# Entry statistics folded into one running sum, and earlier splitting of the third weight slab at FFN and QKV entries

A Trainium2 kernel in raw Bass, reviewed for correctness before it was run.

## The reference

~~~python
import jax, jax.numpy as jnp
from jax import lax
import numpy as np
D_MODEL = 1024
BATCH = 1
SEQ = 512
DEPTH = 2
N_MIXERS = 3
N_A = len(range(0, DEPTH, N_MIXERS))
N_B = len(range(1, DEPTH, N_MIXERS))
N_C = len(range(2, DEPTH, N_MIXERS))
N_SUBLAYERS = 3
N_MOD = 3
CONV_WIDTH = 31
N_HEADS = 16
HEAD_DIM = D_MODEL // N_HEADS
Q_BLOCK = 128
POOL_WINDOWS = (2, 4, 8, 16)
POOL_GROUPS = len(POOL_WINDOWS)
POOL_GROUP_DIM = D_MODEL // POOL_GROUPS
D_FF = ((8 * D_MODEL // 3 + 127) // 128) * 128
EPS = 1e-6
kernel_name = "hybrid_conv_stickbreak_pool_macaron"
def _bc(v, ndim):
    return v.reshape((1,) * (ndim - v.ndim) + v.shape)
def rms_norm(x, g):
    xf = x.astype(jnp.float32)
    y = xf * lax.rsqrt(jnp.mean(xf * xf, axis=-1, keepdims=True) + EPS)
    return (y * _bc(g.astype(jnp.float32), x.ndim)).astype(x.dtype)
def layer_norm(x, g, b):
    xf = x.astype(jnp.float32)
    mu = jnp.mean(xf, axis=-1, keepdims=True)
    var = jnp.mean(jnp.square(xf - mu), axis=-1, keepdims=True)
    y = (xf - mu) * lax.rsqrt(var + EPS)
    y = y * _bc(g.astype(jnp.float32), x.ndim) + _bc(b.astype(jnp.float32), x.ndim)
    return y.astype(x.dtype)
def modulate(x, g, shift, scale):
    return rms_norm(x, g) * (1 + scale[:, None, :]) + shift[:, None, :]
def swiglu(h, w1, w3, w2):
    return (jax.nn.silu(h @ w1) * (h @ w3)) @ w2
def conformer_conv(h, w_in, b_in, dw, dw_b, ln_g, ln_b, w_out, b_out):
    u = jax.nn.glu(h @ w_in + _bc(b_in, 3), axis=-1)
    v = lax.conv_general_dilated(
        u, dw[:, None, :].astype(u.dtype), window_strides=(1,),
        padding=[(CONV_WIDTH - 1, 0)],
        dimension_numbers=("NWC", "WIO", "NWC"),
        feature_group_count=D_MODEL) + _bc(dw_b, 3)
    v = jax.nn.silu(layer_norm(v, ln_g, ln_b))
    return v @ w_out + _bc(b_out, 3)
def stick_breaking_attention(h, w_qkv, q_g, k_g, w_o):
    B, S, _ = h.shape
    qkv = h @ w_qkv
    q, k, v = jnp.split(qkv, 3, axis=-1)
    to_heads = lambda t: t.reshape(B, S, N_HEADS, HEAD_DIM).transpose(0, 2, 1, 3)
    q = rms_norm(to_heads(q), q_g)
    k = rms_norm(to_heads(k), k_g)
    qf = q.astype(jnp.float32) * (HEAD_DIM ** -0.5)
    kf = k.astype(jnp.float32)
    vf = to_heads(v).astype(jnp.float32)
    nb = S // Q_BLOCK
    q_blocks = qf.reshape(B, N_HEADS, nb, Q_BLOCK, HEAD_DIM).transpose(2, 0, 1, 3, 4)
    key_pos = jnp.arange(S)
    def block(args):
        qb, bi = args
        z = jnp.einsum('bhqd,bhkd->bhqk', qb, kf)
        t = bi * Q_BLOCK + jnp.arange(Q_BLOCK)
        mask = (key_pos[None, :] < t[:, None])[None, None]
        neg_log_keep = jnp.where(mask, jax.nn.softplus(z), 0.0)
        rcs = lax.cumsum(neg_log_keep, axis=3, reverse=True)
        suffix = jnp.concatenate([rcs[..., 1:], jnp.zeros_like(rcs[..., :1])], axis=-1)
        a = jnp.where(mask, jnp.exp(jax.nn.log_sigmoid(z) - suffix), 0.0)
        return jnp.einsum('bhqk,bhkd->bhqd', a, vf)
    o = lax.map(block, (q_blocks, jnp.arange(nb)))
    o = o.transpose(1, 0, 3, 2, 4).reshape(B, S, D_MODEL).astype(h.dtype)
    return o @ w_o
def multiscale_pool(h, p_w, p_b, p_scale):
    B, S, _ = h.shape
    hf = h.astype(jnp.float32)
    cs0 = jnp.concatenate([jnp.zeros((B, 1, D_MODEL), jnp.float32), lax.cumsum(hf, axis=1)], axis=1)
    t = jnp.arange(S)
    diffs = []
    for g, w in enumerate(POOL_WINDOWS):
        sl = slice(g * POOL_GROUP_DIM, (g + 1) * POOL_GROUP_DIM)
        c_g = cs0[:, :, sl]
        lag = jnp.concatenate([jnp.zeros((B, w - 1, POOL_GROUP_DIM), jnp.float32), c_g[:, :S + 1 - w]], axis=1)
        cnt = jnp.minimum(t + 1, w).astype(jnp.float32)[None, :, None]
        diffs.append((c_g[:, 1:] - lag) / cnt - hf[:, :, sl])
    d = jnp.stack(diffs, axis=2)
    y = jnp.einsum('bsgc,gcd->bsgd', d, p_w.astype(jnp.float32)) + _bc(p_b.astype(jnp.float32), 4)
    return (y.reshape(B, S, D_MODEL) * _bc(p_scale.astype(jnp.float32), 3)).astype(h.dtype)
def setup_inputs(seed: int = 0) -> dict:
    key = jax.random.key(seed)
    ks = jax.random.split(key, 26)
    n = lambda k, shape, s: jax.random.normal(k, shape, jnp.float32) * s
    D, F, G = D_MODEL, D_FF, POOL_GROUP_DIM
    return {
        "x": n(ks[0], (BATCH, SEQ, D), 1.0),
        "c": n(ks[1], (BATCH, D), 1.0),
        "cond_w": n(ks[2], (D, D), D ** -0.5),
        "cond_b": n(ks[3], (D,), 0.02),
        "ada_w": n(ks[4], (DEPTH, D, N_SUBLAYERS * N_MOD * D), 0.1 * D ** -0.5),
        "ada_b": n(ks[5], (DEPTH, N_SUBLAYERS * N_MOD * D), 0.02),
        "norm_g": 1.0 + n(ks[6], (DEPTH, N_SUBLAYERS, D), 0.02),
        "ffn_w1": n(ks[7], (DEPTH, 2, D, F), D ** -0.5),
        "ffn_w3": n(ks[8], (DEPTH, 2, D, F), D ** -0.5),
        "ffn_w2": n(ks[9], (DEPTH, 2, F, D), F ** -0.5),
        "a_w_in": n(ks[10], (N_A, D, 2 * D), D ** -0.5),
        "a_b_in": n(ks[11], (N_A, 2 * D), 0.02),
        "a_dw": n(ks[12], (N_A, CONV_WIDTH, D), CONV_WIDTH ** -0.5),
        "a_dw_b": n(ks[13], (N_A, D), 0.02),
        "a_ln_g": 1.0 + n(ks[14], (N_A, D), 0.02),
        "a_ln_b": n(ks[15], (N_A, D), 0.02),
        "a_w_out": n(ks[16], (N_A, D, D), D ** -0.5),
        "a_b_out": n(ks[17], (N_A, D), 0.02),
        "b_w_qkv": n(ks[18], (N_B, D, 3 * D), D ** -0.5),
        "b_q_g": 1.0 + n(ks[19], (N_B, HEAD_DIM), 0.02),
        "b_k_g": 1.0 + n(ks[20], (N_B, HEAD_DIM), 0.02),
        "b_w_o": n(ks[21], (N_B, D, D), D ** -0.5),
        "p_w": n(ks[22], (N_C, POOL_GROUPS, G, G), G ** -0.5),
        "p_b": n(ks[23], (N_C, POOL_GROUPS, G), 0.02),
        "p_scale": 1.0 + n(ks[24], (N_C, D), 0.1),
    }
def reference(x, c, cond_w, cond_b, ada_w, ada_b, norm_g, ffn_w1, ffn_w3, ffn_w2,
              a_w_in, a_b_in, a_dw, a_dw_b, a_ln_g, a_ln_b, a_w_out, a_b_out,
              b_w_qkv, b_q_g, b_k_g, b_w_o, p_w, p_b, p_scale):
    B = x.shape[0]
    e = jax.nn.silu(c @ cond_w + cond_b[None, :])
    ia = ib = ic = 0
    for i in range(DEPTH):
        mod = (e @ ada_w[i] + ada_b[i][None, :]).reshape(B, N_SUBLAYERS, N_MOD, D_MODEL)
        shift, scale, gate = mod[:, :, 0], mod[:, :, 1], 1 + mod[:, :, 2]
        h = modulate(x, norm_g[i, 0], shift[:, 0], scale[:, 0])
        x = x + 0.5 * gate[:, 0][:, None, :] * swiglu(h, ffn_w1[i, 0], ffn_w3[i, 0], ffn_w2[i, 0])
        h = modulate(x, norm_g[i, 1], shift[:, 1], scale[:, 1])
        kind = i % N_MIXERS
        if kind == 0:
            y = conformer_conv(h, a_w_in[ia], a_b_in[ia], a_dw[ia], a_dw_b[ia],
                               a_ln_g[ia], a_ln_b[ia], a_w_out[ia], a_b_out[ia])
            ia += 1
        elif kind == 1:
            y = stick_breaking_attention(h, b_w_qkv[ib], b_q_g[ib], b_k_g[ib], b_w_o[ib])
            ib += 1
        else:
            y = multiscale_pool(h, p_w[ic], p_b[ic], p_scale[ic])
            ic += 1
        x = x + gate[:, 1][:, None, :] * y
        h = modulate(x, norm_g[i, 2], shift[:, 2], scale[:, 2])
        x = x + 0.5 * gate[:, 2][:, None, :] * swiglu(h, ffn_w1[i, 1], ffn_w3[i, 1], ffn_w2[i, 1])
    return x
_drawn_inputs = setup_inputs
def setup_inputs(seed=0):
    import zlib
    import numpy as np
    out = dict(_drawn_inputs(seed))
    spreads = {}
    factors = {'cond_b': 8.0,
     'a_b_in': 4.394,
     'a_ln_g': 4.194,
     'a_ln_b': 4.71,
     'a_b_out': 2.816,
     'b_q_g': 8.0,
     'b_k_g': 22.63}
    for name, (base, spread) in spreads.items():
        noise = np.random.default_rng([zlib.crc32(name.encode()), seed]).standard_normal(out[name].shape)
        drawn = base * np.exp(spread * noise) if base else spread * noise
        out[name] = __import__('jax').numpy.asarray(drawn.astype(out[name].dtype))
    for name, factor in factors.items():
        out[name] = (out[name] * factor).astype(out[name].dtype)
    return out
~~~

## The kernel before

This version passed the check below.

Parts that the change does not touch are left out, as marked.

~~~python
from contextlib import ExitStack
import numpy as np
import concourse.bass as bass
from concourse import mybir
F32 = mybir.dt.float32
F32R = mybir.dt.float32r
U32 = mybir.dt.uint32
ALU = mybir.AluOpType
ACT = mybir.ActivationFunctionType
P = 128
S = 512
D = 1024
F = 2816
KD = D // P
KF = F // P
HF = KF // 2
W = 31
PB = [5] * 6 + [6] * 2
TV = [W - 4 * b for b in PB]
PB_AT = [4 * sum(PB[:c]) for c in range(KD)]
PBM = max(PB)
PIVOT = 4
LAG = 2
CENTRED = {6: (0, 1, 2, 3, 4), 7: (5,)}
HEADS = 16
HD = D // HEADS
EPS = 1e-6
EXP_LN_SET = 6
NEG = -1.0e30
SIGNLESS = 0x7FFFFFFF
SLAB = KD * 2 * P
DOWN = HF * P
GW = 512
NFFN = 4
PIECE = [slice(512, 1280), slice(0, 512)]
QL = S + (S - P) + P + (S - 2 * P)
N_UP = [0, 50, 88, 142]
N_DOWN = [n + KF for n in N_UP]
N_CONV = N_DOWN[0] + 2 * KD
N_OUT = N_CONV + KD
N_QKV = N_DOWN[2] + 2 * KD
N_WO = N_QKV + 12
assert N_UP[1] == N_OUT + 4 and N_UP[2] == N_DOWN[1] + 2 * KD and N_UP[3] == N_WO + 4
VEC = {}
# ... lines 45 to 49 left out
NVEC = _at
START = [0, 1, 4, 5, 2, 3]
START_AT = [(0, 1), (2, 3), (4, 5), (6, 7), (8, 9), (0, 1)]
START_USE = [1, 1, 1, 1, 1, 2]
STEP0 = 1
Q_FFN = [6, 20, 31]
Q_BODIES = [11, 11, 7, 0]
Q_DOWN = 17
ENTRY = {0: 0, 1: 1, 3: 2, 4: 3, 5: 4, 6: 5}
FIRST = {0: N_UP[0], 1: N_CONV, 3: N_UP[1], 4: N_UP[2], 5: N_QKV, 6: N_UP[3]}
FFN_ENTRY = [0, 3, 4, 6]
MODS = {0: (0, 0), 1: (0, 1), 3: (0, 2), 4: (1, 0), 5: (1, 1), 6: (1, 2)}
def trunk(nc, x_in, up_in, down_in, mix_in, ada_in, vec_in, dw_in, dwb_in, con_in, ind_in, sel_in, out):
    ctx = ExitStack()
    with ctx:
        def sb(name, shape, dt=F32):
            return ctx.enter_context(nc.sbuf_tensor(name, shape, dt))
        def sem(name):
            return ctx.enter_context(nc.semaphore(name))
        x = sb("x", [P, KD, S])
        with nc.sbuf_tensor("stk0", [P, 6, S], F32R) as stk0:
            pass
        act_tmp = sb("act_tmp", [P, 2, S])
        with nc.sbuf_tensor("sq_tmp", [P, 2, S], F32) as sq_tmp:
# ... lines 74 to 97 left out
        with ExitStack() as scope:
            def ov(name, shape, dt=F32):
                return scope.enter_context(nc.sbuf_tensor(name, shape, dt))
# ... lines 101 to 152 left out
        K_HI, K_LO, Q_HI, Q_LO = range(4)
        ps = ctx.enter_context(nc.psum_tensor("ps", [P, 8, S], F32))
# ... lines 155 to 262 left out
        def vcol(name, i, n=1):
            return vec[:, VEC[name] + i:VEC[name] + i + n]
        def mod(layer, sub, which, i=0, n=KD):
            at = ((layer * 3 + sub) * 3 + which) * KD + i
            return mods[:, at:at + n]
        def f32(ap):
            return ap.bitcast(F32)
        def z_of(t, p):
            base = 3 * S * (t % 2)
            return zps[:, base + PIECE[p].start:base + PIECE[p].stop]
        def spread_bank(b):
            return down_ps[b % 2] if b < KD or b >= 14 else ps[:, 6 + b % 2, :]
        def restack(queue, c, groups):
            queue.wait_ge(u_done, c + 1)
            if c >= 3:
                queue.wait_ge(tapp_done, c - 2)
            n = S + PB[c] - 1
            for g in groups:
                for j in range(4):
                    at = TV[c] + PB[c] * j
                    queue.dma_start(u_blk[32 * j:32 * j + 32, c % 3, g, 0:n],
                                    u[32 * g:32 * g + 32, c % 2, at:at + n]).then_inc(ublk_s[c % 2], 16)
        def h_parts(m):
            return 4 * m + (4 if m > 2 else 0)
        def h_odd_parts(m):
            return 4 * m - (4 if m > 2 else 0)
        def ss_steps(m):
            return 6 * m
        def entry(m):
            return (e_hi, e_lo) if m in (3, 6) else (h_hi, h_lo)
        shift_acc = act_tmp[:, 1, 0:2 * P]
        bias_ps = ps[:, 7, 16:18]
        c_wide, e_wide = (ada_acc[:, 32 * KD * i:32 * KD * (i + 1)].rearrange("p (k r) -> p k r", r=32) for i in range(2))
        def wide(ap):
            return ap.rearrange("p (k r) -> p k r", r=1).broadcast_to((P, KD, 32))
        def bias_steps(m):
            return ENTRY[m] + 1 + (2 if m else 0)
        def qk_square(c):
            return (sq_tmp if c % 4 >= 2 else sq_qk)[:, c % 2, :]
        def t_buf(c):
            return (sq_tmp if c % 4 >= 2 else act_tmp)[:, c % 2, :]
        @block.sync
        def _(sp):
            def load(n, src, cols=SLAB):
                if n >= 2:
                    sp.wait_ge(lo_done, n - 1)
                sp.dma_start(raw[n % 2][:, 0:cols], src).then_inc(raw_s[n % 2], 16)
            def load_ada(a):
                sp.wait_ge(ada_step, 4 * a + (STEP0 - 48))
                sp.dma_start(ada_raw[:, :, :].rearrange("p k n -> p (k n)"), ada_in[a, :, :]).then_inc(ada_s, 16)
            def up_loads(j, i, ada):
                for s in range(2):
                    sp.wait_ge(lo_done, N_UP[j] + 2 * i + s + 1)
                    sp.dma_start(raw[s][:, :], up_in[KF * j + 2 * i + 2 + s, :, :]).then_inc(raw_s[s], 16)
                    if ada:
# ... lines 318 to 407 left out
            for s in range(2):
                load(N_UP[3] + s, up_in[3 * KF + s, :, :])
            ffn_loads(3)
            for d in range(KD):
                sp.wait_ge(x_done, 5 * KD + d + 1)
                sp.dma_start(out[:, d, :], x[:, d, :]).then_inc(out_s, 16)
            sp.wait_ge(out_s, 16 * KD)
        @block.gpsimd
        def _(pool):
            pool.memset(eps_col, EPS).then_inc(ones_done, 1)
            pool.memset(ones[:, :], 1.0).then_inc(ones_done, 1)
            def squares(m, c):
                if c == 0 or c == KD - 1:
                    return
                pool.wait_ge(sq_done, KD * m + c + 1)
                if c > 1:
                    pool.wait_ge(ss_step, ss_steps(m) + c - 1)
                a = sq_tmp[:, 0, :] if c == 1 else ss[:, :]
                pool.tensor_tensor(ss[:, :], a, sq_tmp[:, c % 2, :], ALU.add).then_inc(ss_step, 1)
            def h_odds(m):
                for c in range(1, KD, 2):
                    pool.wait_ge(hhi_done, KD * m + c + 1)
                    pool.tensor_tensor(h_lo[:, c, :], t_buf(c), f32(h_hi[:, c, :]), ALU.subtract) \
                        .then_inc(h_odd_done, 1)
            h_odds(0)
# ... lines 433 to 454 left out
            def distance_add(c):
                pool.wait_ge(sq_done, KD * 2 + c + 1)
                if c > 1:
                    pool.wait_ge(ss_step, ss_steps(2) + c - 1)
                a = prod[:, 0, :] if c == 1 else ss[:, :]
                pool.tensor_tensor(ss[:, :], a, prod[:, c, :], ALU.add).then_inc(ss_step, 1)
            tap_matrices(0)
            for c in range(KD):
# ... lines 463 to 488 left out
        def _(act):
            def hi(n, cols=SLAB):
                act.wait_ge(raw_s[n % 2], 16 * (n // 2 + 1))
                if n >= 2:
                    act.wait_ge(slab_done, n - 1)
                act.activation(wsp[n % 2][:, 0, 0:cols], raw[n % 2][:, 0:cols], ACT.Copy).then_inc(hi_done, 1)
            def square(m, c, src, ready, value):
                act.wait_ge(ready, value)
                if c >= 2:
                    act.wait_ge(ss_step, ss_steps(m) + max(1, c - 2))
                act.activation(sq_tmp[:, c % 2, :], src, ACT.Square).then_inc(sq_done, 1)
            def table():
                act.wait_ge(ones_done, 2)
                act.activation(st[:, 20:21], ones[:, 0:1], ACT.Sqrt)
            def root(m):
                if m == 2:
                    act.wait_ge(vec_step, 4 * m + 1)
                    act.activation(st[:, 4:8], st[:, 0:4], ACT.Sqrt).then_inc(sqrt_done, 1)
                    return
                act.wait_ge(stat_done, m + 1)
                act.activation(st[:, 4:8], row[:, 0:4], ACT.Sqrt, bias=eps_col, scale=1.0 / D) \
                    .then_inc(sqrt_done, 1)
# ... lines 511 to 514 left out
            def h_his(m, layer, sub):
                for c in range(KD):
                    act.wait_ge(t_done, KD * m + c + 1)
                    if entry(m)[0] is h_hi:
                        if c < KD - 1:
                            act.wait_ge(e_used, (KD - 1) * ENTRY[m] + c + 1)
                        else:
                            act.wait_ge(slab_done, FIRST[m] + 1)
                    shift = mod(layer, sub, 0, c, 1)
                    if c % 2:
                        act.activation(t_buf(c), t_buf(c), ACT.Identity, bias=shift).then_inc(hsum_done, 1)
                        act.wait_ge(hsum_done, h_odd_parts(m) + c // 2 + 1)
                        act.activation(h_hi[:, c, :], t_buf(c), ACT.Copy).then_inc(hhi_done, 1)
                    else:
                        act.activation(h_hi[:, c, :], t_buf(c), ACT.Identity, bias=shift).then_inc(hhi_done, 1)
                    if m == 0 and c == 3:
                        hi(N_UP[0] + 2)
            def up_step(j, i, s, split=True, first=None, turn=None):
                n = N_UP[j] + 2 * i + s
                tmp = act_tmp[:, s, :]
                if first is not None:
                    tmp = up_tmp[0]
                    act.wait_ge(u0_done, 2 * ENTRY[first] + 1)
                    act.wait_ge(bias_done, bias_steps(first))
                    act.activation(tmp, tmp, ACT.Silu, bias=b0[:, 0:1]).then_inc(silu_done, 1)
                else:
                    act.wait_ge(slab_done, n + 1)
                    act.activation(tmp, pair[s][0], ACT.Silu).then_inc(silu_done, 1)
                act.wait_ge(g_full, KF * j + 2 * i + (s if turn is None else turn) + 1)
                act.activation(g_hi[:, 2 * i + s, :], tmp, ACT.Copy).then_inc(ghi_done, 1)
                if split:
                    act.wait_ge(raw_s[s], 16 * (N_UP[j] // 2 + 2) + 16 * i)
                    act.activation(wsp[s][:, 0, :], raw[s][:, :], ACT.Copy).then_inc(hi_done, 1)
            def ffn(j, m, nxt, last=False):
                nb = Q_BODIES[j]
                if j == 0:
                    up_step(0, 0, 1, turn=0)
                    up_step(0, 0, 0, split=False, first=0, turn=1)
                else:
                    for s in range(2):
                        up_step(j, 0, s, first=FFN_ENTRY[j] if s == 0 else None)
                with act.Fori(1, 10) as i:
                    for s in range(2):
                        up_step(j, i, s)
                for s in range(2):
                    up_step(j, 10, s, split=False)
                    hi(N_DOWN[j] + s, DOWN)
                if not last:
                    table()
                for d in range(KD):
                    if d < KD - 1:
                        hi(N_DOWN[j] + 2 * d + 2, DOWN)
                        hi(N_DOWN[j] + 2 * d + 3, DOWN)
                    elif not last:
                        hi(nxt)
                    if not last:
                        square(m, d, x[:, d, :], x_done, KD * max(0, m - 2) + d + 1)
                        entry_high(m, d)
                if not last:
                    hi(nxt + 1)
            act.wait_ge(ones_done, 2)
            act.activation(st[:, 21:22], ones[:, 0:1], ACT.Silu)
# ... lines 577 to 579 left out
            for c in range(4):
                square(0, c, x[:, c, :], x_in_s[0], 16)
            hi(N_UP[0])
            table()
            for c in range(4):
# ... lines 585 to 599 left out
            for c in range(KD):
                if c == 0:
                    act.wait_ge(u0_done, 2 * ENTRY[1] + 1)
                    act.wait_ge(bias_done, bias_steps(1))
                    act.activation(prod[:, 0, :], prod[:, 0, :], ACT.Sigmoid, bias=b0[:, 1:2]).then_inc(sig_done, 1)
# ... lines 605 to 712 left out
        def _(dve):
            def lo(n, cols=SLAB):
                dve.wait_ge(hi_done, n + 1)
                dve.tensor_tensor(wsp[n % 2][:, 1, 0:cols], raw[n % 2][:, 0:cols], f32(wsp[n % 2][:, 0, 0:cols]), ALU.subtract) \
# ... lines 717 to 743 left out
            def factor(m):
                vv, sd, y0, y1 = st[:, 0:4], st[:, 4:8], st[:, 8:12], st[:, 16:20]
                if m == 2:
                    dve.wait_ge(stat_done, m + 1)
                    dve.wait_ge(off_step, 3)
                    dve.scalar_tensor_tensor(out=vv, in0=ln_sq, scalar=1.0 / D, in1=off_sq, op0=ALU.mult,
# ... lines 750 to 780 left out
            def entry_low(m, c):
                dve.wait_ge(ehi_done, KD * ENTRY[m] + c + 1)
                e = entry(m)
                dve.scalar_tensor_tensor(out=e[1][:, c, :], in0=x[:, c, :], scalar=gs[:, c:c + 1],
                                         in1=f32(e[0][:, c, :]), op0=ALU.mult, op1=ALU.subtract).then_inc(elo_done, 1)
            def shift_sums(m):
# ... lines 787 to 792 left out
                for k in range(KD):
                    src, w = slab[:, 2 * k * P:2 * (k + 1) * P], mod(*MODS[m], 0, k, 1)
                    if k == 0:
                        dve.tensor_scalar(shift_acc, src, w, None, ALU.mult).then_inc(shift_step, 1)
                    else:
                        dve.wait_ge(shift_step, KD * ENTRY[m] + k)
                        dve.scalar_tensor_tensor(out=shift_acc, in0=src, scalar=w, in1=shift_acc, op0=ALU.mult,
                                                 op1=ALU.add).then_inc(shift_step, 1)
            def keep_bias(m):
                dve.wait_ge(bias_sum, ENTRY[m] + 1)
                if m == 1:
                    for b in range(2):
# ... lines 805 to 807 left out
                else:
                    dve.tensor_copy(b0[:, :], bias_ps).then_inc(bias_done, 1)
            def first_factor(m, dst, src):
                if src is pair[0][0] or src is pair[0][1]:
                    dve.wait_ge(slab_done, FIRST[m] + 1)
                dve.wait_ge(fac_kept, ENTRY[m] + 1)
                return dve.tensor_tensor(dst, src, ss[:, :], ALU.mult)
            def h_lows(m, layer, sub):
# ... lines 816 to 823 left out
                for c in range(0, KD, 2):
# ... lines 825 to 829 left out
                    for b in (c, c + 1):
                        if b >= 4 and b % 2:
                            dve.wait_ge(h_odd_done, h_odd_parts(m) + b // 2 - 1)
                        elif b >= 4:
                            dve.wait_ge(h_done, h_parts(m) + b // 2 - 1)
                        dve.scalar_tensor_tensor(out=t_buf(b), in0=x[:, b, :], scalar=gs[:, b:b + 1],
                                                 in1=row, op0=ALU.mult, op1=ALU.mult).then_inc(t_done, 1)
                    dve.wait_ge(hhi_done, KD * m + c + 1)
                    dve.scalar_tensor_tensor(out=h_lo[:, c, :], in0=t_buf(c), scalar=mod(layer, sub, 0, c, 1),
                                             in1=f32(h_hi[:, c, :]), op0=ALU.add, op1=ALU.subtract) \
                        .then_inc(h_done, 1)
                dve.tensor_copy(ss[:, :], row).then_inc(fac_kept, 1)
                if m == 0:
                    for b in range(2):
                        first_factor(0, up_tmp[b], pair[0][b]).then_inc(u0_done, 1)
                    lo(N_UP[0] + 2)
            def gate(layer, sub, k, factor_):
                dve.wait_ge(mod_done, 2 + 18 * layer + 6 * sub + 6)
                dve.tensor_scalar(gt[:, :], mod(layer, sub, 2), 1.0, factor_, ALU.add, ALU.mult).then_inc(gate_done, 1)
                dve.wait_ge(gate_done, k)
            def x_add(d, src):
                dve.scalar_tensor_tensor(out=x[:, d, :], in0=src, scalar=gt[:, d:d + 1], in1=x[:, d, :],
                                         op0=ALU.mult, op1=ALU.add).then_inc(x_done, 1)
            def up_step(j, i, s, ada, split=True, take=True, first=None, turn=None, between=None):
                n = N_UP[j] + 2 * i + s
                f = KF * j + 2 * i + (s if turn is None else turn)
                tmp = act_tmp[:, s, :]
                if first is not None:
                    tmp = up_tmp[0]
                    for b in range(2 if first else 0):
                        first_factor(first, up_tmp[b], pair[0][b]).then_inc(u0_done, 1)
                    dve.wait_ge(silu_done, f + 1)
                    dve.wait_ge(u0_done, 2 * ENTRY[first] + 2)
                    dve.scalar_tensor_tensor(out=tmp, in0=up_tmp[1], scalar=b0[:, 1:2], in1=tmp, op0=ALU.add,
                                             op1=ALU.mult).then_inc(g_full, 1)
                else:
                    dve.wait_ge(silu_done, f + 1)
                    dve.tensor_tensor(tmp, tmp, pair[s][1], ALU.mult).then_inc(g_full, 1)
                if between:
                    between()
                dve.wait_ge(ghi_done, f + 1)
                dve.tensor_tensor(g_lo[:, 2 * i + s, :], tmp, f32(g_hi[:, 2 * i + s, :]),
                                  ALU.subtract).then_inc(g_done, 1)
                if split:
                    dve.wait_ge(hi_done, n + 3)
                    dve.tensor_tensor(wsp[s][:, 1, :], raw[s][:, :], f32(wsp[s][:, 0, :]), ALU.subtract) \
                        .then_inc(lo_done, 1)
                elif first != 0:
                    lo(N_DOWN[j] + s, DOWN)
                if ada:
                    q = Q_FFN[j] + i
                    if s == 0 and take:
                        ada_take(q - 1)
                    dve.wait_ge(ada_s, 16 * (2 * q - 11 + s))
                    ada_half(q, s, ada_raw, ada_acc[:, :])
            def ffn(j, k, layer, sub, nxt, last=False, m=None):
                nb = Q_BODIES[j]
                if j == 0:
                    def first_half(s):
                        dve.wait_ge(ada_s, 16 * (2 * Q_FFN[0] - 11 + s))
                        ada_half(Q_FFN[0], s, ada_raw, ada_acc[:, :])
                    up_step(0, 0, 1, False, turn=0, between=lambda: first_half(0))
                    dve.wait_ge(h_odd_done, 4)
                    dve.wait_ge(g_done, 1)
                    shift_sums(0)
                    keep_bias(0)
                    first_half(1)
                    up_step(0, 0, 0, False, split=False, first=0, turn=1)
                else:
                    for s in range(2):
                        up_step(j, 0, s, bool(nb), take=False, first=FFN_ENTRY[j] if s == 0 else None)
                if nb:
                    with dve.Fori(1, min(nb, 10)) as i:
                        for s in range(2):
                            up_step(j, i, s, True)
                if nb < 10:
                    with dve.Fori(max(nb, 1), 10) as i:
                        for s in range(2):
                            up_step(j, i, s, False)
                    if nb:
                        ada_take(Q_FFN[j] + nb - 1)
                for s in range(2):
                    up_step(j, 10, s, nb == 11, split=False)
                gate(layer, sub, k, 0.5)
                if m:
                    gains(m, *MODS[m])
                for d in range(KD):
                    if d < KD - 1:
                        lo(N_DOWN[j] + 2 * d + 2, DOWN)
                    elif not last:
                        if m:
                            shift_sums(m)
                        lo(nxt)
                    if m and d >= 1:
                        entry_low(m, d - 1)
                    dve.wait_ge(slab_done, N_DOWN[j] + 2 * d + 2)
                    x_add(d, down_ps[d % 2])
                    if d < KD - 1:
                        lo(N_DOWN[j] + 2 * d + 3, DOWN)
                    if j == 0 and 1 <= d <= 6:
                        q, s = Q_DOWN + (d - 1) // 2, (d - 1) % 2
# ... lines 931 to 945 left out
            def square_add(c):
                dve.wait_ge(sq_done, c + 1)
                if c > 1:
                    dve.wait_ge(ss_step, c - 1)
                a = sq_tmp[:, 0, :] if c == 1 else ss[:, :]
                dve.tensor_tensor(ss[:, :], a, sq_tmp[:, c % 2, :], ALU.add).then_inc(ss_step, 1)
            for c in range(1, 4):
                square_add(c)
# ... lines 954 to 968 left out
            def taps(c, lo_t, hi_t):
                for t in range(lo_t, hi_t):
# ... lines 971 to 973 left out
                    if t == 0:
                        dve.tensor_scalar(dst, src, w, vcol("dw_b", c), ALU.mult, ALU.add).then_inc(tap_step, 1)
                    elif t >= 2:
                        if t == 3:
                            dve.wait_ge(tap_one, c + 1)
                        else:
                            dve.wait_ge(tap_step, tap_steps(c, max(2, t - 1)))
                        dve.scalar_tensor_tensor(out=dst, in0=src, scalar=w, in1=dst, op0=ALU.mult, op1=ALU.add) \
                            .then_inc(tap_step, 1)
# ... lines 983 to 986 left out
            def from_pivot(c):
                dve.wait_ge(pivot_done, 1)
                dve.wait_ge(v_done, c + 1)
                dve.scalar_tensor_tensor(out=prod[:, c, :], in0=pivot_row, scalar=-1.0 / (PIVOT * P), in1=v[:, c, :],
                                         op0=ALU.mult, op1=ALU.add).then_inc(cen_done, 1)
            first_factor(1, prod[:, 0, :], pair[0][1]).then_inc(u0_done, 1)
            first_factor(1, prod[:, 1, :], pair[0][0]).then_inc(u0_done, 1)
            for j in range(4):
                b = slice(32 * j, 32 * j + 32)
# ... lines 996 to 1002 left out
            for c in range(KD):
# ... lines 1004 to 1008 left out
                if c == 0:
                    dve.wait_ge(u0_done, 2 * ENTRY[1] + 2)
                    value, bias, gate_ = prod[:, 1, :], b0[:, 0:1], prod[:, 0, :]
                dve.scalar_tensor_tensor(out=u[:, c % 2, W - 1:], in0=value, scalar=bias, in1=gate_, op0=ALU.add,
# ... lines 1013 to 1117 left out
                                         in1=spread_bank(b), op0=ALU.mult, op1=ALU.mult).then_inc(qkn_done, 1)
            def split_qk(c):
                dve.wait_ge(qkn_done, KD + c + 1 if c < 2 else 2 * KD)
                if c >= 1:
                    dve.wait_ge(stk_s[(c - 1) % 2], 128 * ((c - 1) // 2 + 1))
                dve.tensor_copy(parted[:, K_HI, :], qk[:, KD + c, :]).then_inc(qkhi_done, 1)
                dve.tensor_copy(parted[:, Q_HI, :], qk[:, c, :]).then_inc(qkhi_done, 1)
            for s in range(12):
                n = N_QKV + s
                if s < 8:
                    dve.wait_ge(slab_done, n + 1)
                if s == 0:
                    for b in range(2):
                        first_factor(5, qk[:, b, :], pair[0][b]).then_inc(u0_done, 1)
                        dve.wait_ge(u0_done, 2 * ENTRY[5] + b + 1)
                        dve.tensor_scalar(qk[:, b, :], qk[:, b, :], b0[:, b:b + 1], None, ALU.add).then_inc(qk_done, 1)
                elif s < 8:
                    for b in range(2):
                        dve.tensor_copy(qk[:, 2 * s + b, :], pair[s % 2][b]).then_inc(qk_done, 1)
                if s < 11:
                    lo(n + 2)
                if s == 4:
                    head_factors(0)
                if s == 8:
                    head_factors(1)
                if s >= 5:
                    for b in range(2 * (s - 5), 2 * (s - 5) + 2):
                        normalise(b)
                if s in (9, 10):
                    split_qk(s - 9)
            def magnitude(t):
                dve.wait_ge(z_done, 2 * t + 2)
                dve.tensor_scalar(sp_abs[:, t % 2, PIECE[1]].bitcast(U32), z_of(t, 1).bitcast(U32), SIGNLESS, None,
                                  ALU.bitwise_and).then_inc(abs_done, 1)
            def softplus(t, p):
                w = sp_abs[:, t % 2, PIECE[p]]
                dve.wait_ge(ln_step, 5 * t + 2 * p + 3)
                dve.scalar_tensor_tensor(out=w, in0=z_of(t, p), scalar=0.0, in1=w, op0=ALU.max, op1=ALU.add) \
                    .then_inc(sp_done, 1)
                dve.wait_ge(sp_done, 2 * t + p + 1)
# ... lines 1158 to 1198 left out
        def _(pe):
# ... lines 1200 to 1203 left out
            def two_chunks(slot, banks, m=None, between=None, at_k=2):
                w = wsp[slot]
                for k in range(KD):
                    if k == at_k and between:
                        between()
                    at = [slice((2 * k + b) * P, (2 * k + b + 1) * P) for b in range(2)]
                    if m is None:
                        for b in range(2):
                            last = triple(banks[b], w[:, 0, at[b]], w[:, 1, at[b]], h_hi[:, k, :], h_lo[:, k, :],
# ... lines 1213 to 1215 left out
                    for b in range(2):
                        for part in range(2):
                            pe.matmul(banks[b], w[:, part, at[b]], h_hi[:, k, :], start=(k == 0 and part == 0),
                                      stop=False, skip_group_check=True)
                    if m == 2 or k % 2 == 0:
                        pe.wait_ge(h_done, h_parts(m) + (k if m == 2 else k // 2) + 1)
                    else:
                        pe.wait_ge(h_odd_done, h_odd_parts(m) + k // 2 + 1)
                    for b in range(2):
                        last = pe.matmul(banks[b], w[:, 0, at[b]], h_lo[:, k, :], start=False, stop=(k == KD - 1),
                                         skip_group_check=True)
                return last
            def first_slab(m):
                hi_, lo_ = entry(m)
                w = wsp[0]
                if m in (3, 6):
                    pe.wait_ge(x_done, KD * (m - 2) + KD - 2)
                for k in range(KD):
                    if k == (2 if m else 5):
                        sums(m)
                    if k == 6 and m == 0:
                        start_group(4)
                    if k == (5 if m else 7):
                        spread(m)
                        if m:
                            bias_sums(m)
                    pe.wait_ge(ehi_done, KD * ENTRY[m] + k + 1)
                    pe.wait_ge(elo_done, KD * ENTRY[m] + k + 1)
                    for b in range(2):
                        at = slice((2 * k + b) * P, (2 * k + b + 1) * P)
                        last = triple(pair[0][b], w[:, 0, at], w[:, 1, at], hi_[:, k, :], lo_[:, k, :],
                                      k == 0, k == KD - 1)
                    if k < KD - 1:
                        last.then_inc(e_used, 1)
                return last
            def bias_sums(m):
                pe.wait_ge(shift_step, KD * (ENTRY[m] + 1))
                if m in (1, 4):
                    pe.wait_ge(mod_done, (Q_DOWN + 2 if m == 1 else Q_FFN[1] + 10) + 1)
                for b in range(2):
                    last = pe.matmul(bias_ps[:, b:b + 1], shift_acc[:, b * P:(b + 1) * P], ones[:, 0:1], start=True,
                                     stop=True, skip_group_check=True)
                last.then_inc(bias_sum, 1)
            def two_chunks_in_turn(slot, banks):
                w = wsp[slot]
                for b in range(2):
                    for k in range(KD):
                        at = slice((2 * k + b) * P, (2 * k + b + 1) * P)
                        last = triple(banks[b], w[:, 0, at], w[:, 1, at], h_hi[:, k, :], h_lo[:, k, :],
                                      k == 0, k == KD - 1)
                    last.then_inc((half_done, slab_done)[b], 1)
            def stats(m):
                sums(m)
                spread(m)
            def sums(m):
                def add(src, first, sem_):
                    for c in range(4):
                        last = pe.matmul(row[:, c:c + 1], src[:, c * P:(c + 1) * P], ones[:, 0:1],
                                         start=(first and c == 0), stop=not first, skip_group_check=True)
                    if sem_ is not None:
                        last.then_inc(sem_, 1)
                pe.wait_ge(ss_step, ss_steps(m) + 6)
                add(ss, True, None)
                pe.wait_ge(sq_done, KD * m + KD)
                add(sq_tmp[:, 1, :], False, stat_done)
            def spread(m):
                pe.wait_ge(rdiag_done, 2 * m + 1)
                pe.matmul(row, ones_r[:, :], fac_hi, start=True, stop=False)
                pe.wait_ge(rdiag_done, 2 * m + 2)
                pe.matmul(row, ones_r[:, :], fac_lo, start=False, stop=True).then_inc(row_done, 1)
            def ada_reduce(q):
                pe.wait_ge(ada_step, 8 * q + (STEP0 - 40))
                for b in range(4):
                    last = pe.matmul(ada_rows[32 * b:32 * b + 32, :, :], ones[:, 0:32],
                                     ada_acc[:, :].rearrange("p (n b r) -> p n b r", n=4, b=4)[:, :, b, :],
                                     start=True, stop=True, skip_group_check=True)
                last.then_inc(ada_sum, 1)
            def start_group(n):
# ... lines 1294 to 1308 left out
                last.then_inc(ada_sum, 1)
            def up_step(j, i, s, m, ada, at_k=2):
                pe.wait_ge(lo_done, N_UP[j] + 2 * i + s + 1)
                reduce_ = (lambda: ada_reduce(Q_FFN[j] + i - 1)) if ada and s == 1 else None
                two_chunks(s, pair[s], m, reduce_, at_k).then_inc(slab_done, 1)
            def ffn(j, m):
                nb = Q_BODIES[j]
                pe.wait_ge(lo_done, N_UP[j] + 1)
                first_slab(m).then_inc(slab_done, 1)
                if m == 0:
# ... lines 1319 to 1356 left out
            def conv_in(c):
                pe.wait_ge(lo_done, N_CONV + c + 1)
                if c == 2:
                    pe.wait_ge(u0_done, 2 * ENTRY[1] + 2)
                elif c > 2:
                    pe.wait_ge(u_done, c - 1)
# ... lines 1363 to 1365 left out
                two_chunks(c % 2, pair[c % 2], 1 if c == 1 else None, pivot if c == PIVOT + LAG else None, 6) \
                    .then_inc(slab_done, 1)
            def token_sums(dst, src, start, stop):
                for b in range(4):
                    last = pe.matmul(dst[:, b:b + 1], src[:, b * P:(b + 1) * P], ones[:, 0:1],
# ... lines 1371 to 1400 left out
            token_sums(ln_sum, v[:, KD - 1, :], False, True).then_inc(lnsum_done, 1)
            pe.wait_ge(ss_step, ss_steps(2) + 6)
            token_sums(ln_sq, ss, True, False)
            pe.wait_ge(sq_done, KD * 2 + KD)
            token_sums(ln_sq, prod[:, KD - 1, :], False, True).then_inc(stat_done, 1)
            spread(2)
            for i in range(4):
# ... lines 1408 to 1416 left out
            def head_sums(g):
                pe.wait_ge(con_s, 48)
                pe.wait_ge(qksq_done, 4 * g + 4)
                for j in range(4):
                    last = pe.matmul(ps[32 * j:32 * j + 32, 6 + g // 2, :], ind[:, (4 * g + j) % KD, :],
                                     qk_square(j), start=(g % 2 == 0), stop=(g % 2 == 1), skip_group_check=True)
                last.then_inc(ind_done, 1)
            def head_spread(b):
                pe.wait_ge(y_done, 2 * (b // KD) + 2)
                if 2 <= b < 14:
                    pe.wait_ge(qkn_done, b - 1)
                w = sel[:, b % KD, :]
                pe.matmul(spread_bank(b), w, y_hi[:, :], start=True, stop=False)
                pe.matmul(spread_bank(b), w, y_lo[:, :], start=False, stop=True).then_inc(bc_done, 1)
            for s in range(12):
                n = N_QKV + s
                pe.wait_ge(lo_done, n + 1)
                if s == 0:
                    first_slab(5).then_inc(slab_done, 1)
                elif s < 8:
                    two_chunks(s % 2, pair[s % 2], 5 if s == 1 else None).then_inc(slab_done, 1)
                else:
                    if s >= 10:
                        pe.wait_ge(vf_done, 2 * (s - 9))
                    w = wsp[s % 2]
                    for c in range(4):
                        dst = pair[s % 2][c // 2][:, 256 * (c % 2):256 * (c % 2) + 256]
                        for k in range(KD):
                            at = slice(2 * P * k, 2 * P * (k + 1))
                            cols = slice(P * c, P * (c + 1))
# ... lines 1447 to 1455 left out
            def span(base, c, q0):
                return slice(base + at_key[c] + q0 - P * c, base + at_key[c] + S - P * c)
            def logits(t, p):
                base = 3 * S * (t % 2)
# ... lines 1460 to 1481 left out
            def suffix(t, p):
                base = 3 * S * (t % 2)
                blocks = ((1, 2, 3), (0,))[p]
                for part in (sp_hi, sp_lo):
                    pe.wait_ge(sphi_done if part is sp_hi else splo_done, 2 * t + p + 1)
                    for c in blocks:
                        for later in range(c, 4):
# ... lines 1489 to 1539 left out
def kernel(**inputs):
# ... lines 1541 to 1575 left out
    for name, v in (("x_t", x_t), ("up", up), ("down", down), ("mix", mix), ("ada", ada), ("vec", vec), ("dw", dw), ("dw_blk", dw_blk),
# ... lines 1577 to 1579 left out
        args.append(nc.dram_tensor(name + "_d", v.shape, F32, kind="ExternalInput").ap())
    out = nc.dram_tensor("out_t", (P, KD, S), F32, kind="ExternalOutput").ap()
# ... lines 1582 to 1586 left out
~~~

## The change

For every entry norm except the first, the GpSimd chain now also adds the eighth square. The PE then forms the token sums from `ss` alone, with four small matmuls instead of eight, one k-step later in the first slab. The high and low parts of the slab two ahead are made earlier: ScalarE runs `hi(FIRST[m] + 2)` inside `h_his`, and VectorE runs `lo(n + 2)` before waiting for SiLU. At QKV entry `lo` moves ahead of the first-slab evacuation, and the PE gains an explicit wait before it reuses that PSUM pair.

~~~diff
--- before.py
+++ after.py
@@ -286,9 +286,9 @@
             return 4 * m + (4 if m > 2 else 0)
         def h_odd_parts(m):
             return 4 * m - (4 if m > 2 else 0)
         def ss_steps(m):
-            return 6 * m
+            return 6 * m + (m > 1) + max(0, m - 3)
         def entry(m):
             return (e_hi, e_lo) if m in (3, 6) else (h_hi, h_lo)
         shift_acc = act_tmp[:, 1, 0:2 * P]
         bias_ps = ps[:, 7, 16:18]
@@ -416,9 +416,9 @@
         def _(pool):
             pool.memset(eps_col, EPS).then_inc(ones_done, 1)
             pool.memset(ones[:, :], 1.0).then_inc(ones_done, 1)
             def squares(m, c):
-                if c == 0 or c == KD - 1:
+                if c == 0:
                     return
                 pool.wait_ge(sq_done, KD * m + c + 1)
                 if c > 1:
                     pool.wait_ge(ss_step, ss_steps(m) + c - 1)
@@ -526,10 +526,10 @@
                         act.wait_ge(hsum_done, h_odd_parts(m) + c // 2 + 1)
                         act.activation(h_hi[:, c, :], t_buf(c), ACT.Copy).then_inc(hhi_done, 1)
                     else:
                         act.activation(h_hi[:, c, :], t_buf(c), ACT.Identity, bias=shift).then_inc(hhi_done, 1)
-                    if m == 0 and c == 3:
-                        hi(N_UP[0] + 2)
+                    if m in FFN_ENTRY and c == 3:
+                        hi(FIRST[m] + 2)
             def up_step(j, i, s, split=True, first=None, turn=None):
                 n = N_UP[j] + 2 * i + s
                 tmp = act_tmp[:, s, :]
                 if first is not None:
@@ -551,9 +551,9 @@
                     up_step(0, 0, 1, turn=0)
                     up_step(0, 0, 0, split=False, first=0, turn=1)
                 else:
                     for s in range(2):
-                        up_step(j, 0, s, first=FFN_ENTRY[j] if s == 0 else None)
+                        up_step(j, 0, s, split=s > 0, first=FFN_ENTRY[j] if s == 0 else None)
                 with act.Fori(1, 10) as i:
                     for s in range(2):
                         up_step(j, i, s)
                 for s in range(2):
@@ -857,8 +857,10 @@
                 if first is not None:
                     tmp = up_tmp[0]
                     for b in range(2 if first else 0):
                         first_factor(first, up_tmp[b], pair[0][b]).then_inc(u0_done, 1)
+                    if first:
+                        lo(n + 2)
                     dve.wait_ge(silu_done, f + 1)
                     dve.wait_ge(u0_done, 2 * ENTRY[first] + 2)
                     dve.scalar_tensor_tensor(out=tmp, in0=up_tmp[1], scalar=b0[:, 1:2], in1=tmp, op0=ALU.add,
                                              op1=ALU.mult).then_inc(g_full, 1)
@@ -873,9 +875,9 @@
                 if split:
                     dve.wait_ge(hi_done, n + 3)
                     dve.tensor_tensor(wsp[s][:, 1, :], raw[s][:, :], f32(wsp[s][:, 0, :]), ALU.subtract) \
                         .then_inc(lo_done, 1)
-                elif first != 0:
+                elif first is None:
                     lo(N_DOWN[j] + s, DOWN)
                 if ada:
                     q = Q_FFN[j] + i
                     if s == 0 and take:
@@ -896,9 +898,9 @@
                     first_half(1)
                     up_step(0, 0, 0, False, split=False, first=0, turn=1)
                 else:
                     for s in range(2):
-                        up_step(j, 0, s, bool(nb), take=False, first=FFN_ENTRY[j] if s == 0 else None)
+                        up_step(j, 0, s, bool(nb), split=s > 0, take=False, first=FFN_ENTRY[j] if s == 0 else None)
                 if nb:
                     with dve.Fori(1, min(nb, 10)) as i:
                         for s in range(2):
                             up_step(j, i, s, True)
@@ -1126,16 +1128,17 @@
                 n = N_QKV + s
                 if s < 8:
                     dve.wait_ge(slab_done, n + 1)
                 if s == 0:
+                    lo(n + 2)
                     for b in range(2):
                         first_factor(5, qk[:, b, :], pair[0][b]).then_inc(u0_done, 1)
                         dve.wait_ge(u0_done, 2 * ENTRY[5] + b + 1)
                         dve.tensor_scalar(qk[:, b, :], qk[:, b, :], b0[:, b:b + 1], None, ALU.add).then_inc(qk_done, 1)
                 elif s < 8:
                     for b in range(2):
                         dve.tensor_copy(qk[:, 2 * s + b, :], pair[s % 2][b]).then_inc(qk_done, 1)
-                if s < 11:
+                if 0 < s < 11:
                     lo(n + 2)
                 if s == 4:
                     head_factors(0)
                 if s == 8:
@@ -1230,9 +1233,9 @@
                 w = wsp[0]
                 if m in (3, 6):
                     pe.wait_ge(x_done, KD * (m - 2) + KD - 2)
                 for k in range(KD):
-                    if k == (2 if m else 5):
+                    if k == (3 if m else 5):
                         sums(m)
                     if k == 6 and m == 0:
                         start_group(4)
                     if k == (5 if m else 7):
@@ -1267,18 +1270,22 @@
             def stats(m):
                 sums(m)
                 spread(m)
             def sums(m):
-                def add(src, first, sem_):
+                def add(src, first, stop, sem_):
                     for c in range(4):
                         last = pe.matmul(row[:, c:c + 1], src[:, c * P:(c + 1) * P], ones[:, 0:1],
-                                         start=(first and c == 0), stop=not first, skip_group_check=True)
+                                         start=(first and c == 0), stop=stop, skip_group_check=True)
                     if sem_ is not None:
                         last.then_inc(sem_, 1)
+                if m:
+                    pe.wait_ge(ss_step, ss_steps(m) + 7)
+                    add(ss, True, True, stat_done)
+                    return
                 pe.wait_ge(ss_step, ss_steps(m) + 6)
-                add(ss, True, None)
+                add(ss, True, False, None)
                 pe.wait_ge(sq_done, KD * m + KD)
-                add(sq_tmp[:, 1, :], False, stat_done)
+                add(sq_tmp[:, 1, :], False, True, stat_done)
             def spread(m):
                 pe.wait_ge(rdiag_done, 2 * m + 1)
                 pe.matmul(row, ones_r[:, :], fac_hi, start=True, stop=False)
                 pe.wait_ge(rdiag_done, 2 * m + 2)
@@ -1430,8 +1437,10 @@
                 pe.matmul(spread_bank(b), w, y_lo[:, :], start=False, stop=True).then_inc(bc_done, 1)
             for s in range(12):
                 n = N_QKV + s
                 pe.wait_ge(lo_done, n + 1)
+                if s == 2:
+                    pe.wait_ge(u0_done, 2 * ENTRY[5] + 2)
                 if s == 0:
                     first_slab(5).then_inc(slab_done, 1)
                 elif s < 8:
                     two_chunks(s % 2, pair[s % 2], 5 if s == 1 else None).then_inc(slab_done, 1)
~~~

## The check

The check is the build for the chip, then a run in the instruction-level simulator with its race detector on. The run must end, and the outputs must be finite and agree with the reference within bounds. The ways it can end:

A. it passes
B. a data race: two accesses to the same memory (SBUF, PSUM or DRAM) that nothing orders, a PSUM bank conflict among them
C. a semaphore race: a wait that different increments can meet, or an increment or clear that is not ordered with a wait and can change what the wait sees
D. deadlock or hang: instructions wait on each other for ever, whether the build finds the cycle, the simulator stops, or the run times out
E. NaN or inf turns up in an output or on the way
F. wrong values: finite, but they differ from the reference by more than the check allows
G. a read of memory that was never written or still holds another tile's data, or an access out of bounds
H. the build refuses the kernel: no space, an operand or instruction that the hardware rules do not allow, or a check of the builder such as low-precision accumulation
I. the chip stops the program with an error

## The review, before the run

**Running-sum counts.** `squares(m, c)` now makes steps for c = 1..7. Norm 0 keeps VectorE's six `square_add` steps and norm 2 keeps six `distance_add` steps.
- The starting counts must therefore be 0, 6, 13, 19, 26, 33, 40 for m = 0..6. `6 * m + (m > 1) + max(0, m - 3)` gives exactly these.
- `sums` waits for `ss_steps(m) + 7`: 13, 26, 33, 40, 47 for m = 1, 3, 4, 5, 6. Norm 2's explicit `ss_steps(2) + 6` is 19, also right.
- ScalarE's `ss_steps(m) + max(1, c - 2)` still protects both `sq_tmp` halves.
- The old early return for `KD - 1` suggests that callers already run c over the full range. The call sites are not shown.

**Dropping the PE's `sq_done` wait.** Pool step 7 itself waits for `KD * m + 8`, so `ss_step` carries ScalarE's last square and the `x_done` behind it. `t_buf(3)` and `tensor_copy(ss, row)`, later writers of `sq_tmp[:, 1]` and `ss`, come after stat_done, root, factor and spread. They are therefore ordered after the pool's read.

**PSUM flags in `sums`.** Column 0 has start and clears the bank's written bits. Columns 1..3 have no start and overwrite. Stop on every column changes nothing; the first pass relied on the same overwrite before. The fp32 sum is the same apart from its association.

**Sums at k = 3.** The PE now needs `ehi`/`elo` of chunk 2 before the statistics. `entry_low(m, d - 1)` runs inside the down loop, before the last `x_add`, so no cycle forms for m = 1, 4, 5. For m = 3 and 6 the loops are hidden but should have the same form.

**`hi` and `lo` counts, j ≥ 1.** `hi(N_UP + 2)` raises `hi_done` to N_UP + 3. ScalarE's step 0 has `split=s > 0`, so it is not repeated, and step 1 makes N_UP + 4. VectorE's `lo(n + 2)` makes `lo_done` N_UP + 3, then step 1 makes N_UP + 4. N_UP is 50, 88, 142, all even, so the `raw_s` threshold equals the old one. `elif first is None` keeps the step-0 call from issuing a stray down-slab `lo`; step 10 still issues it. j = 0 skips `if first:` and keeps its `lo` in `h_lows`.

**Reuse of `wsp[0]` and blocking in `h_his`.** `hi` waits for `slab_done >= FIRST + 1`, so the first slab's reads are over. While ScalarE waits at c = 3, the PE needs only the earlier `ehi`/`elo` and `shift_step`. In the FFN path `shift_sums` precedes `lo(nxt)`. SP needs only `lo_done >= N_UP + 1` to fetch the slab. No cycle is visible.

**`pair[0]` overwritten after `lo`, FFN.** Both `first_factor` reads precede `lo(n + 2)` on VectorE, and the PE waits for that `lo_done`. This relies on VectorE completing in order. The passing kernel appears to rely on it too: QKV copies of `pair[s % 2]` are followed by `lo(n + 2)` with no wait between, and m = 0 has the same order.

**`pair[0]` at QKV.** Here `lo` comes first, so `lo_done` no longer covers the evacuation. The new `pe.wait_ge(u0_done, 2 * ENTRY[5] + 2)` wants 10. Five entries of two increments supply exactly 10, and s = 2 is the first reuse of pair 0.

**Least trust.** VectorE at QKV s = 0 now waits for `hi(N_QKV + 2)` before it produces `qk_done`. If ScalarE's hidden loop squared chunk 0 or 1 before that `hi`, the two would wait for ever. `hi` needs only `raw_s` and `slab_done`, so it naturally goes first. A hidden hard-coded `ss_step` threshold would be the other way to fail.

Operand shapes are unchanged, no buffer is added, and every tile read is written first.

Chances: A 84%, B 5%, C 1%, D 7%, E 0.5%, F 1.5%, G 0.5%, H 0.5%, I 0%.
Forecast: A.

## The result

The version passed the check. It also gave the right result on a Trainium2 chip.

## An earlier try

An earlier version of this change failed with a data race:

~~~text
PsumBankConflict: PSUM bank conflict (core 0): PE WRITE(ps) and the earlier DVE READ(ps) both use PSUM bank 0, partitions 0-31, and nothing orders them: the earlier instruction is DVE instruction #1006 and engine PE is only synchronized with DVE instructions through #1005. Two engines may not access one 2048-byte PSUM bank within the same 32-partition quadrant at the same time, reads included and whether or not their bytes overlap (here partitions 0-127 on DVE and 0-127 on PE): the bank is one single-ported RAM per partition and the hardware does not arbitrate. On trn2 the NEFF runs to completion and NRT reports TRAINIUM_NC_ERROR_TYPE_PSUM_COLLISION (NRT_EXEC_COMPLETED_WITH_ERR, code 1004), a colliding read can return corrupted data and a colliding Activation or DVE write is mostly dropped; measured for every pairing of a PE write, an Activation read or write and a DVE read or write in one block, clean across quadrants and across banks. Order the two with a semaphore wait, or put them on different banks. (neuron-cc's scheduler fences such pairs, in a pass concourse does not run; Tile serializes the accesses to each PSUM bank.)
[cut]
~~~

From that version to this one:

~~~diff
--- before.py
+++ after.py
@@ -1432,18 +1432,20 @@
                 pe.wait_ge(y_done, 2 * (b // KD) + 2)
                 if 2 <= b < 14:
                     pe.wait_ge(qkn_done, b - 1)
                 w = sel[:, b % KD, :]
                 pe.matmul(spread_bank(b), w, y_hi[:, :], start=True, stop=False)
                 pe.matmul(spread_bank(b), w, y_lo[:, :], start=False, stop=True).then_inc(bc_done, 1)
             for s in range(12):
                 n = N_QKV + s
                 pe.wait_ge(lo_done, n + 1)
+                if s == 2:
+                    pe.wait_ge(u0_done, 2 * ENTRY[5] + 2)
                 if s == 0:
                     first_slab(5).then_inc(slab_done, 1)
                 elif s < 8:
                     two_chunks(s % 2, pair[s % 2], 5 if s == 1 else None).then_inc(slab_done, 1)
                 else:
                     if s >= 10:
                         pe.wait_ge(vf_done, 2 * (s - 9))
                     w = wsp[s % 2]
                     for c in range(4):
~~~

## Which parts matter

Each of these was run through the same check:

- the change without its part at lines 290 to 420 (from `return 6 * m`) of the kernel before: deadlocked ("DeadlockException: Deadlock detected! / simulate(): machine quiescent with 38 timeline(s) still parked — deadlock: /   core 0 I-1174: parked on SemWait { wait: SyncWait { sync_type: semaphore, id: 136, ant_name: Some("stat_done"), wait_mode: sem_ge_imm, wait_value: Some(2), wait_reg: None }, receive_overhead_ns: 8 }")
- the change without its part at lines 530 to 555 (from `if m == 0 and c == 3:`) of the kernel before: deadlocked ("DeadlockException: Deadlock detected! / simulate(): machine quiescent with 47 timeline(s) still parked — deadlock: /   core 0 I-1492: parked on SemWait { wait: SyncWait { sync_type: semaphore, id: 159, ant_name: Some("g_full"), wait_mode: sem_ge_imm, wait_value: Some(23), wait_reg: None }, receive_overhead_ns: 8 }")
- the change without its part at lines 1271 to 1434 (from `def add(src, first, sem_):`) of the kernel before: failed with a data race ("RaceCondition: Single-core race (core 0) / WRITE(ss) without proper synchronization with prior op READ(ss) which is PE instruction #1871, but this WRITE is only synchronized with PE instructions through #1848. / Prior Instruction I-5470 :  PE Matmult wait:S[ss_step]>=12 out=[dt.float32@ps_set+3072:[[4096, 128], [1, 1]]] in=[dt.float32@ones_set:[[128, 128], [1, 1]], dt.float32@ss_set:[[512, 128], [1, 128]]] start_tensor_calc=True stop_tensor_calc=False tile_size=(128, 128) tile_position=(0, 0) ")

## Why

The change holds because several edits that belong in pairs were made together. In each pair the count or the wait moved along with the work.

**PSUM pair 0 at QKV entry.** VectorE now runs `lo(n + 2)` before the two `first_factor(5, ...)` reads of `pair[0]`. At s = 2 the PE's `pe.wait_ge(lo_done, n + 1)` is met by that `lo`, which says nothing of the reads after it. The new `pe.wait_ge(u0_done, 2 * ENTRY[5] + 2)` asks for 10. Entries 0, 1, 3, 4 and 5 each give two increments, so 10 means both reads are done.

The earlier try differs only in lacking this wait. It failed because the PE was "only synchronized with DVE instructions through #1005", while the bank was read by #1006. These adjacent numbers fit `lo` followed at once by the first read; that match is read from code order.

**PSUM pair 0 at FFN entries.** There the reads come first and `lo(n + 2)` follows. The PE waits for `lo_done` at N_UP + 3 before it writes `pair[0]` again. The checker's "through" wording counts a synchronised VectorE instruction as covering the earlier ones, and the check passed with no extra wait here. Putting `lo` ahead of the reads here, without a wait, is not run.

**ScalarE's early `hi`.** In `up_step`, VectorE runs `lo(n + 2)`, then waits for SiLU, then raises `g_full`. ScalarE does its SiLU, waits for `g_full`, and in the old order makes the next high part only after that. So `hi(FIRST[m] + 2)` must come earlier, in `h_his`.

With the ScalarE part left out, the run parked on `g_full` at 23. `KF` is 22, so 22 * 1 + 0 + 0 + 1 = 23 is j = 1, i = 0, s = 0. ScalarE waits for VectorE's `g_full`. VectorE, earlier in its own stream, waits in `lo(52)` for `hi_done` 53, which ScalarE makes only later.

**The seventh step.** `squares` now adds c = 7, and `sums(1)` waits for 6 + 7 = 13.
- With the pool and `ss_steps` part left out, norms 0 and 1 give only 12 steps. The PE stops inside `first_slab(1)`, before the matmul that raises `stat_done`. The printed waiter wants `stat_done` 2, which fits `root(1)`. On the pool the next step after norm 1 is `distance_add(1)`, which needs `sq_done` 18, a square of norm 2.
- With the PE part left out, old `sums` reads `ss` at `ss_step` 12. That is the same value which lets the pool start its c = 7 write to `ss`. The run reported `WRITE(ss)` against the PE's read with "wait:S[ss_step]>=12". The message does not name the writer's engine; the c = 7 add is the write that nothing orders after that read. This run also lacked the s = 2 wait, but it stopped at `ss` first.

In the full version the PE reads `ss` only after step 7. The later `tensor_copy(ss[:, :], row)` follows `stat_done`, the root and the spread.

**Not settled.** Keeping `sums` at k = 2 and leaving out only VectorE's edits are not run. Whether the move to k = 3 is needed or only helps speed is therefore open, and no timing is shown.

## On a chip

The version also gave the right result on a Trainium2 chip, so a correct run there is settled; how often it was run and how fast it is are not shown. The Trainium skill's PSUM page says the hardware does not arbitrate two engines on one bank and quadrant, so safety on the chip rests on waits such as the one on `u0_done`, not on timing.

## The review in hindsight

The forecast was right. The deciding step was seeing that at QKV entry "`lo` comes first, so `lo_done` no longer covers the evacuation", and then counting that the new wait wants 10 and that five entries supply 10. The earlier try without that wait failed there, so the wait is needed.

The running-sum table (13 at m = 1) and the `hi`/`lo` counts were also worked with numbers. The runs without the pool part and without the PE part failed where the running-sum counts stop matching. The run without ScalarE's part failed on order, not on a count.

There is one real gap. The review said that while ScalarE waits at c = 3, "the PE needs only the earlier `ehi`/`elo` and `shift_step`". `bias_sums` also waits on `mod_done` when `m in (1, 4)`, and entry 4 is one of the FFN entries where ScalarE now blocks. That wait is visible and should have been traced to its producer before the review wrote that no cycle is visible. The passing run shows that it does no harm here.

## What to carry to other kernels

When a step is moved ahead of a PSUM read on the same engine, check every wait that used that step's semaphore to cover the read. Such a wait may no longer cover the read, and then another wait is needed, such as one on a semaphore that the read itself raises. When a consumer is moved earlier, check whether its producer on the other engine must move too, and look for a wait between the old and new places that closes a cycle. When a running sum gains a term, change the producer, the cumulative count and the reader's threshold together: one side alone gave a deadlock, the other a race.
